# A change to a kernel

A Trainium2 kernel in raw Bass. Each change is traced through the code before it is run; then its result is given, and at the end why.

## The inputs

From the reference program:

~~~python
D_MODEL = 1024
BATCH = 1
SEQ = 256
DEPTH = 2
N_HEADS = 8
N_KV_HEADS = 2
HEAD_DIM = 64
Q_PER_KV = N_HEADS // N_KV_HEADS
ATTN_WIDTH = N_HEADS * HEAD_DIM
KV_WIDTH = N_KV_HEADS * HEAD_DIM
N_BRANCH = 3
CMP_LEN = 32
CMP_STRIDE = 16
CMP_HIDDEN = 128
SEL_LEN = 64
SEL_TOPK = 16
N_LOCAL_SEL = 2
WINDOW = 512
Q_BLOCK = 64
CONV_WIDTH = D_MODEL // 2
CONV_KERNEL = 31
MIX_WIDTH = ATTN_WIDTH + CONV_WIDTH
IN_WIDTH = ATTN_WIDTH + 6 * KV_WIDTH + N_HEADS * N_BRANCH + 2 * CONV_WIDTH
ROPE_THETA = 500000.0
ROPE_DIM = HEAD_DIM // 4
D_FF = 7 * D_MODEL // 2
N_EXPERTS = 8
TOP_K = 2
MOE_BLOCK = 128
EPS = 1e-6
GRID_W = 64
CTX_LEN = 256
N_MIXERS = 4
ROPE_THETA_2 = 10000.0
NEG_INF = -1e30
Q_BLOCK_2 = 128
D_FF_2 = -(-(8 * D_MODEL) // (3 * 256)) * 256
SWA_HEADS = D_MODEL // HEAD_DIM
SWA_KV_HEADS = 4
SWA_WINDOW = 128
NA_HEADS = D_MODEL // HEAD_DIM
NA_KH = 8
NA_KW = 16
NA_QCB = 16
NA_SLAB = 2 * NA_KW
POOL_WINDOWS = (2, 4, 8, 16)
POOL_GROUPS = len(POOL_WINDOWS)
def setup_inputs(seed=0):
    out = dict(first_inputs(seed))
    for name, value in second_inputs(seed + 1).items():
        if name != "x":
            out[name + "_2"] = value
    return out
def setup_inputs(seed=0):
    import zlib
    import numpy as np
    out = dict(_drawn_inputs(seed))
    spreads = {}
    factors = {'q_norm_g': 5.591,
     'k_norm_g': 4.055,
     'cmp_pos_k': 7.355,
     'conv_ln_b': 3.106,
     'b_ada_2': 6.117,
     'g_mix_2': 8.0,
     'g_ffn_2': 3.683,
     'swa_g_q_2': 8.0,
     'swa_g_k_2': 8.0,
     'swa_sink_2': 8.0,
     'na_g_q_2': 8.0,
     'na_g_k_2': 8.0,
     'na_rpb_2': 8.0}
    for name, (base, spread) in spreads.items():
        noise = np.random.default_rng([zlib.crc32(name.encode()), seed]).standard_normal(out[name].shape)
        drawn = base * np.exp(spread * noise) if base else spread * noise
        out[name] = jnp.asarray(drawn.astype(out[name].dtype))
    for name, factor in factors.items():
        out[name] = (out[name] * factor).astype(out[name].dtype)
    return out
~~~

## The kernel

This version passes the check below. Parts that the changes do not touch are left out, as marked.

~~~python
import math
from contextlib import ExitStack
import numpy as np
import concourse.bass as bass
from concourse import mybir
F32 = mybir.dt.float32
I32 = mybir.dt.int32
U32 = mybir.dt.uint32
ALU = mybir.AluOpType
ACT = mybir.ActivationFunctionType
AX = mybir.AxisListType
P = 128
S = 256
QT = S // P
D = 1024
KC = D // P
HD = 64
# ... lines 18 to 21 left out
TAPS = 31
POOL_CHANNEL = 3
CW = 512
CC = CW // P
AW = 512
COLW = 256
SLOTS = 6
FF1, FF2 = 3584, 2816
NE = 8
CAP = 96
HALVES = ((0, 512), (2048, 384))
MOE_SLOTS = 10
# ... lines 34 to 40 stand in the diff
QKV = ("c4 c0 c1 nx c2 x4 x0 kc x1 kx x2 q0 x3 c3 c5 q1 x5".split(),
       "x0 x1 nc x2 q0 x3 x4 q1 c4 x5 c5 x6 kx0 c6 kc0 x7 c7 x8 kx1 c8 kc1 x9 c9 x10 c10 c11 x11".split())
QKV_TILES = ((4, 0, 1, 2, 3, 5), tuple(range(12)))
FIRST_VALUE = (5, 8)
GW = 64
GROWS = S // GW
SKW = 127
NDR = 2 * GROWS - 1
MAGIC = 12582912.0
TWO_PI = (6.28125, 0.00193500518798828125, 3.01991598196e-7)
def constant_layout():
    at, out = 0, {}
    for name, n in (("ident", P), ("strip", 2 * STRIPS), ("ones", P), ("causal", QT * S), ("cmp", QT * NCMP), ("swa", 3 * S),
# ... lines 54 to 57 left out
def shape_constants():
# ... lines 59 to 84 left out
    put("strip", p[:, None] == 32 * (np.arange(2 * STRIPS) // 2) + np.arange(2 * STRIPS) % 2)
    return c
def free(a, dims, off=0):
    return bass.AP(tensor=a.tensor, offset=a.offset + off, ap=[list(a.ap[0])] + dims)
# ... lines 89 to 143 left out
def scalar_banks():
# ... lines 145 to 160 left out
    for l in range(2):
        for item in FRONT[l]:
            scalar() if item[0] in "qs" else vector({"kv": 2, "cols": 3, "ada": 0}.get(item, 1))
# ... lines 164 to 166 left out
    for i in range(2):
        for item in QKV[i]:
            if item[0] in "xc":
                scalar() if int(item[1:]) < FIRST_VALUE[i] else vector(1)
            elif item not in ("nc", "nx"):
# ... lines 172 to 178 left out
def build(nc, a, out):
    ctx = ExitStack()
    with ctx:
# ... lines 182 to 189 left out
        cond_raw = sem("cond_raw")
        cond_ready = sem("cond_ready")
# ... lines 192 to 215 left out
        params = sem("params")
        params_pool = sem("params_pool")
        pos_clear = sem("pos_clear")
# ... lines 219 to 269 left out
        x_loaded = sem("x_loaded")
# ... lines 271 to 301 left out
        vector_chain = sem("vector_chain")
# ... lines 303 to 312 left out
        layout, cwidth = constant_layout()
        ring = sb("ring", [P, SLOTS * 2048])
        const = sb("const", [P, cwidth])
# ... lines 316 to 337 left out
        colA = sb("colA", [P, 104])
# ... lines 339 to 341 left out
        cond = sb("cond", [P, KC * 32])
# ... lines 343 to 346 left out
        w2 = sb("w2", [P, 2 * 2 * HD])
# ... lines 348 to 366 left out
        scrap = sb("scrap", [P, 1])
# ... lines 368 to 374 left out
        def cst(name, n=P):
            at, w = layout[name]
            return const[0:n, at:at + w]
        ident = cst("ident")
        zeros = cst("before")[:, 0:1]
        xv = x[:, :].rearrange("p (t n) -> p t n", t=QT)
        xcv = xc[:, :].rearrange("p (t n) -> p t n", t=QT)
        hTv = hT[:, :].rearrange("p (k t) -> p k t", k=KC)
# ... lines 383 to 411 left out
        DOWN_PARTS = 6
# ... lines 413 to 418 left out
        condv = cond[:, :].rearrange("p (k s) -> p k s", s=32)
# ... lines 420 to 433 left out
        w2v = w2[:, :].rearrange("p (l w d) -> p l w d", l=2, w=2)
        convv = convw[:, :].rearrange("p (c n) -> p c n", c=CC)
        W = {n: a[n] for n in a}
        w_in = [W["w_in"][i] for i in range(2)]
        w_out = [W["w_out"][i] for i in range(2)]
        w_ada = [W["w_ada_2"][i] for i in range(2)]
        w_gu = [W["w_gate_up_2"][i] for i in range(2)]
        w_dn = [W["w_down_2"][i] for i in range(2)]
# ... lines 442 to 445 left out
        def ada_tile(w, n):
            group, part = divmod(n, KC // 2)
            return w[256 * part:256 * part + 256, D * group:D * group + D].rearrange("(a p) n -> p a n", p=P), ("row", D)
        stream = []
        for l in range(2):
            mods = iter(range(24))
            for item in FRONT[l]:
                if item == "ada":
                    stream.append(("tile",) + ada_tile(w_ada[l], next(mods)))
                elif item in ("w2", "cols", "ht", "gt"):
                    continue
                elif item in ("cmp0", "cmp1"):
                    w = W[("cmp_w1_k", "cmp_w1_v")[int(item[3])]][l]
# ... lines 459 to 464 left out
            if l == 0:
                stream.append(("ffn", W["ffn_w_gate"][0], W["ffn_w_up"][0], 0, W["ffn_w_down"][0], FF1 // COLW))
            else:
                stream.append(("moe",))
        stream += [("tile",) + col_tile(W["swa_w_qkv_2"][0], 256 * j) for j in QKV_TILES[0]]
        swa_o = [("tile",) + row_tile(W["swa_w_o_2"][0], t) for t in range(4)]
        ffn2 = [("ffn", w_gu[i], w_gu[i], FF2, w_dn[i], FF2 // COLW) for i in range(2)]
        stream += swa_o + [ffn2[0]] + swa_o + [ffn2[0]]
        stream += [("tile",) + col_tile(W["na_w_qkv_2"][0], 256 * j) for j in QKV_TILES[1]]
        stream += [("tile",) + row_tile(W["na_w_o_2"][0], t) for t in range(4)] + [ffn2[1]]
        ffn_plan, n = [], 0
        for item in stream:
# ... lines 477 to 506 left out
        COL = {}
        for name in ("attn_norm_g", "ffn_norm_g", "conv_b", "conv_ln_g", "conv_ln_b", "g_mix_2", "g_ffn_2"):
            n = W[name].shape[0] * W[name].shape[1] // P
            row_loads.append((rowsA[at:at + n, :], W[name].rearrange("l (k p) -> (l k) p", p=P)))
            COL[name] = at
            at += n
        row_loads.append((rowsA[at:at + 8, :], W["c_2"].rearrange("b (k p) -> (b k) p", p=P)))
        row_loads.append((rowsA[at + 8:at + 16, :], W["c_ctx_2"].rearrange("(k p) -> k p", p=P)))
        COL["cond"] = at
        loads.append((rowsB[:, :], W["b_ada_2"].rearrange("l (k p) -> (l k) p", p=P)))
        loads.append((rowsC[0:32, :], W["cmp_pos_k"].rearrange("l (i a) d -> (l i) (a d)", a=2)))
        loads.append((rowsC[32:64, :], W["cmp_pos_v"].rearrange("l (i a) d -> (l i) (a d)", a=2)))
        loads.append((rowsD[:, :], W["conv_w"].rearrange("l k c -> (l k) c")))
        for l in range(2):
            loads.append((gain1[:, 256 * l:256 * l + 64], bcast(W["q_norm_g"], 64 * l, 64)))
            for j, br in enumerate((1, 2, 0)):
                loads.append((gain1[:, 256 * l + 64 * (j + 1):256 * l + 64 * (j + 2)],
                              bcast(W["k_norm_g"], 64 * (3 * l + br), 64)))
            loads.append((w2v[:, l, 0, :], W["cmp_w2_k"][l]))
            loads.append((w2v[:, l, 1, :], W["cmp_w2_v"][l]))
        for j, name in enumerate(("swa_g_q_2", "swa_g_k_2", "na_g_q_2", "na_g_k_2")):
            loads.append((gain2[:, 64 * j:64 * j + 64], bcast(W[name], 0, 64)))
        loads.append((sink[:, :], bcast(W["swa_sink_2"], 0, 16)))
        loads.append((router[:, :].rearrange("p (k e) -> p k e", k=KC),
                      W["moe_router"][0].rearrange("(k p) e -> p k e", p=P)))
        pos_loads = [(posi[:, t:t + 1], rows(W["positions"], t * P, [[1, P], [1, 1]])) for t in range(QT)]
        pos_loads.append((posi[0:NCMP, 2:3], rows(W["positions"], 31, [[16, NCMP], [1, 1]])))
# ... lines 534 to 537 left out
            def due(name, k=1):
                seen[name] = seen.get(name, 0) + k
                return seen[name]
# ... lines 541 to 552 left out
        def value_view(b, which, kc, layer1):
            br, cols = b.v
            c = cols[which]
# ... lines 556 to 563 left out
                return bigc[:, o:o + HD]
            if b.kt == "swa_ctx":
                kc += QT
            src, o = (big, kc * 1536) if kc < QT else (bigc, (kc - QT) * 1536)
            return src[:, o + c:o + c + HD]
        @block.sync
        def _(sp):
            n = 0
            after_moe = []
            def load(n, src, kind):
                if n % SLOTS in after_moe:
                    i = after_moe.pop(after_moe.index(n % SLOTS))
# ... lines 576 to 584 stand in the diff
                    load(n, item[1], item[2])
                    n += 1
                elif item[0] == "ffn":
                    _, wg, wu, uoff, wd, groups = item
                    for g in range(groups):
                        for w, off in ((wg, 0), (wu, uoff)):
                            load(n, *col_tile(w, off + g * COLW))
                            n += 1
                    for g in range(groups):
                        load(n, *row_tile(wd, g))
                        n += 1
                else:
                    wg = W["moe_w_gate"][0].rearrange("e k f -> (e k) f")
                    wu = W["moe_w_up"][0].rearrange("e k f -> (e k) f")
                    wd = W["moe_w_down"][0].rearrange("e f n -> (e f) n")
                    with sp.Fori(0, NE) as e:
                        for m, tile in enumerate(moe_tiles):
# ... lines 602 to 609 left out
                            sp.wait_ge(slot_free[i], e * moe_uses[i] + (m // MOE_SLOTS + 1))
                            sp.dma_start(moe_view(tile), src).then_inc(tile_loaded[i], 16)
                    sp.wait_ge(slot_free[6], 1 + NE * moe_uses[6])
                    sp.dma_start(xcv, W["ctx_2"][0].rearrange("(t p) n -> p t n", p=P)).then_inc(xc_loaded, 16)
                    after_moe += range(SLOTS)
            for q in range(QT):
                sp.wait_ge(x_final, q + 1)
                sp.dma_start(out[0, q * P:q * P + P, :], xv[:, q, :]).then_inc(stored, 16)
            sp.wait_ge(stored, 16 * QT)
        @block.gpsimd
        def _(pool):
# ... lines 621 to 624 left out
            pool.wait_ge(pos_clear, 1)
# ... lines 626 to 629 left out
            for l in range(2):
                pool.wait_ge(conv_padded, l + 1)
                for k in range(TAPS):
                    wk = convv[:, POOL_CHANNEL, l * TAPS + k:l * TAPS + k + 1]
                    src = padded[:, POOL_CHANNEL, k:k + S]
                    if k == 0:
                        o = COL["conv_b"] + CC * l + POOL_CHANNEL
                        pool.tensor_scalar(y[:, POOL_CHANNEL, :], src, wk, colA[:, o:o + 1], ALU.mult, ALU.add)\
# ... lines 638 to 662 left out
            pool.dma_start(rv[:, :, 48:79], W["na_rpb_2"][0, :, 4:4 + NDR, :]).then_inc(rpb_loaded, 16)
# ... lines 664 to 687 left out
        def _(pe):
# ... lines 689 to 694 left out
                pos["tile"] += 1
                pe.wait_ge(tile_loaded[n % SLOTS], 16 * (n // SLOTS + 1 + moe_loads[n % SLOTS]))
                return slot_view(n, kind)
            def bank():
                n = pos["t"]
                pos["t"] += 1
                return pt[n % 2], bank_filled[n % 2], n // 2 + 1, bank_emptied[n % 2]
            ada_at = [0]
            def ada_tiles(count):
                for _ in range(count):
                    group, part = divmod(ada_at[0], KC // 2)
# ... lines 706 to 711 stand in the diff
                            ins = pe.matmul(mod_sums[32 * j:32 * j + 32, :], condv[:, 2 * part + k, :],
                                            w[:, k, j * COLW:j * COLW + COLW], start=(part == 0 and k == 0),
                                            stop=(part == KC // 2 - 1 and k == 1), skip_group_check=True)
                            if k == j == 0:
                                behind(ins)
                    if part == KC // 2 - 1:
                        ins.then_inc(mod_filled, 1)
                        mark_used()
                    else:
                        ins.then_inc(tile_used, 1)
            def turn_mod(n):
                pe.wait_ge(mod_row, n + 1)
                for h in range(2):
                    o = 2 * (2 * STRIPS * n + h)
                    ins = pe.matmul(free(pada[:, o:o + 1], [[4, STRIPS], [1, 2]]), modrow[:, h * P:h * P + P], cst("strip"),
# ... lines 727 to 769 left out
            def attention(batches, layer1=False, mods=0, beside=None, conv=None, behind_sums=False):
# ... lines 771 to 776 left out
                def scores(i):
# ... lines 778 to 780 left out
                    elif behind_sums:
# ... lines 782 to 808 left out
                def output(i):
# ... lines 810 to 817 left out
                    if b.gate == 0:
                        pe.matmul(po[:, 0:S], free(zeros, [[0, P]]), const[:, 0:S], start=True, stop=True)
# ... lines 820 to 885 left out
            def ffn(src, groups, fresh):
# ... lines 887 to 911 left out
                def gate_up(i):
# ... lines 913 to 919 left out
                    elif i > 3:
# ... lines 921 to 981 left out
            def gate_up(e, kind, half, release, between):
                w = HALVES[half][1]
                for kc in range(KC):
# ... lines 985 to 998 left out
                    if kc < len(between):
                        between[kc]()
# ... lines 1001 to 1026 left out
            def moe_sparse():
                for half in range(2):
                    pe.wait_ge(picked, half + 1)
                    for k in range(KC):
                        t, filled, uses, emptied = bank()
                        pe.wait_ge(emptied, uses)
                        for q in range(QT):
                            ins = pe.matmul(t[:, 0:4 * CAP], xv[:, q, k * P:k * P + P],
# ... lines 1035 to 1069 left out
            def moe_dense():
# ... lines 1071 to 1087 left out
                def blocks(e, kind, half, nth):
                    for kc in range(KC):
                        arrived(e, (kind, half, kc, 0))
                    for b in range(HALVES[half][1] // P * 4):
# ... lines 1092 to 1094 left out
                        for kc in range(KC):
                            ins = pe.matmul(into, moe_view((kind, half, kc, 0))[:, b * P:b * P + P],
                                            hTv[:, kc, :], start=(kc == 0), stop=(kc == KC - 1))
# ... lines 1098 to 1133 left out
            def turn_columns():
                pe.wait_ge(params, 16 * (1 + len(loads[0::2])))
# ... lines 1136 to 1156 left out
            def turn_heads(src, width, first, nheads, part=None):
                for q in range(QT):
                    for c4 in range(0, nheads // 2, 4) if part is None else (4 * part,):
# ... lines 1160 to 1169 left out
            def turn_ahead():
                for q in range(QT):
                    pe.wait_ge(normed, due("normed"))
                    for j in range(2):
                        t, filled, uses, emptied = bank()
                        pe.wait_ge(emptied, uses)
                        for k in range(4):
                            o = (4 * j + k) * P
                            ins = pe.matmul(t[:, k * P:k * P + P], xv[:, q, o:o + P], turner[:, q * P:q * P + P],
# ... lines 1179 to 1186 left out
            def behind_experts():
                for i in range(2):
                    tiles0, weights = pos["tile"], {}
                    pos["tile"] += len(QKV_TILES[i])
                    def project(item, ready=None):
# ... lines 1192 to 1196 left out
                        token_tile(weights[m], COLW, hTv if stream_ == "x" else hTcv, ready,
# ... lines 1198 to 1201 left out
                    for item in QKV[i][:-1]:
                        if item in ("nc", "nx"):
                            for q in range(QT):
                                turn_tokens(xcv if item == "nc" else xv, q)
                        elif item[0] in "xc":
                            if i == 0 and item == first_of["c"]:
                                project(item, lambda q: pe.wait_ge(ctx_taken, q + 1))
                            elif item == first_of["xc"[i]]:
# ... lines 1210 to 1212 left out
                        elif i == 0:
                            pe.wait_ge(heads_ready, {"kc": 1, "kx": 5, "q0": 7, "q1": 9}[item])
# ... lines 1215 to 1218 left out
                        else:
                            pe.wait_ge(heads_ready, 10 + {"q0": 2, "q1": 4, "kx0": 7, "kc0": 8, "kx1": 11, "kc1": 12}[item])
                            if item[0] == "q":
                                turn_heads(big, 3072, 0, 16, int(item[1]))
                            elif item[1] == "x":
                                turn_heads(big, 3072, 1024, 16, int(item[2]))
                            else:
                                turn_heads(bigc, 2048, 0, 16, int(item[2]))
                    pe.wait_ge(qT_ready, due("qT_ready"))
                    attention(swa_batches(False) if i == 0 else na_batches(), layer1=(i == 1),
                              beside=lambda: project(QKV[i][-1]))
                    if i == 0:
                        pe.wait_ge(heads_ready, 10)
                        turn_heads(bigc, 1536, 0, 16)
                    mixer_end(i, 0, hTv, xv)
                    if i == 0:
# ... lines 1235 to 1241 stand in the diff
                    if item == "ada":
                        ada_tiles(1)
                        continue
                    if item == "cols":
                        turn_columns()
                        continue
                    if item in ("cmp0", "cmp1"):
                        if item == "cmp0":
                            pe.wait_ge(blocks_ready, due("blocks_ready"))
                        which = int(item[3])
                        w = tile(("cmp", P))
# ... lines 1253 to 1260 left out
                        continue
                    if item == "w2":
# ... lines 1263 to 1274 left out
                        continue
                    if item in ("ht", "gt"):
                        n = 30 if item == "ht" else 24
                        if item == "ht":
# ... lines 1279 to 1283 left out
                        for part in range(2):
                            ins = transpose(t[:, part * n:part * n + n], turned_in[0:n, part * P:part * P + P], n)
                            if part == 0:
                                behind(ins)
                        ins.then_inc(filled, 1)
                        continue
# ... lines 1290 to 1293 left out
                    if item == "kv":
                        for which in range(2):
                            t, filled, uses, emptied = bank()
                            pe.wait_ge(emptied, uses)
                            for k in range(KC):
                                ins = pe.matmul(t[:, 0:S], w[:, k, which * P:which * P + P], hTv[:, k, :],
# ... lines 1300 to 1303 left out
                    elif item == "g":
                        t, filled, uses, emptied = bank()
                        pe.wait_ge(emptied, uses)
                        for k in range(KC):
                            ins = pe.matmul(t[0:n, 0:S], w[:, k, 0:n], hTv[:, k, :], start=(k == 0), stop=(k == KC - 1))
# ... lines 1309 to 1311 left out
                    elif item[0] != "u":
                        token_tile(w, n, hTv, into=qk_filled)
                    else:
                        t, filled, uses, emptied = bank()
                        pe.wait_ge(emptied, uses)
                        for q in range(QT) if fresh is not None else [None]:
# ... lines 1318 to 1320 left out
                            for h in range(2):
                                for k in range(KC):
                                    ins = pe.matmul(t[:, h * S + lo:h * S + hi], w[:, k, h * P:h * P + P], hTv[:, k, lo:hi],
# ... lines 1324 to 1366 left out
                project_out(hTv, xv, conv=True)
# ... lines 1368 to 1370 left out
                if l == 0:
                    ffn(hTv, FF1 // COLW, xv)
                else:
                    t, filled, uses, emptied = bank()
                    pe.wait_ge(emptied, uses)
                    for q in range(QT):
                        turned_half(xv, q)
                        for k in range(KC):
                            ins = pe.matmul(t[:, q * NE:q * NE + NE], hTv[:, k, q * P:q * P + P],
# ... lines 1380 to 1398 left out
                    pos.update(state[0])
                    group0[0] = state[1]
                    waited.clear()
                    waited.update(state[2])
                    with pe.If(fullest > CAP):
                        moe_dense()
                        behind_experts()
        @block.scalar
        def _(act):
            due = counter()
            act.dma_start(xv, W["x"][0].rearrange("(t p) n -> p t n", p=P)).then_inc(x_loaded, 16)
# ... lines 1410 to 1416 stand in the diff
                    act.wait_ge(x_ready, due("x_ready"))
                    act.activation(prob[:, 2048 + q * D:2048 + q * D + D], src[:, q, :], ACT.Square,
                                   accum_out=den[:, q:q + 1]).then_inc(squares, 1)
                    root(den[:, 2 + q:3 + q])
            def root(v):
                act.wait_ge(root_in, due("root_in"))
                act.activation(v, v, ACT.Sqrt).then_inc(root_out, 1)
            mods = [0]
            def mod_rows(count):
                for _ in range(count):
                    n, part = divmod(mods[0], KC // 2)
                    mods[0] += 1
                    if part == KC // 2 - 1:
# ... lines 1430 to 1515 left out
            def experts():
                X = pacc[:, 0:512]
                gate_bank = [pacc[:, 512 * i:512 * i + 512] for i in range(3)] * 2
                def expert(e, between=None):
# ... lines 1520 to 1529 left out
                    for h in range(2):
# ... lines 1531 to 1533 left out
                        if h == 0 and between is not None:
                            between()
                def context_stats():
                    act.wait_ge(xc_loaded, 16)
                    act.wait_ge(slot_free[9], 1 + NE * moe_uses[9])
                    act.activation(scrap[:, :], scrap[:, :], ACT.Sqrt)
                    for q in range(QT):
                        act.activation(prob[:, 2048 + q * D:2048 + q * D + D], xcv[:, q, :], ACT.Square,
                                       accum_out=den[:, 4 + q:5 + q]).then_inc(ctx_squared, 1)
                    for q in range(QT):
                        act.wait_ge(ctx_scaled, q + 1)
                        act.activation(den[:, 6 + q:7 + q], den[:, 6 + q:7 + q], ACT.Sqrt).then_inc(ctx_rooted, 1)
# ... lines 1546 to 1555 stand in the diff
                if l:
                    norm_stats(xv)
# ... lines 1558 to 1564 stand in the diff
                        act.wait_ge(u_ready, due("u_ready"))
                        act.activation(ug[:, 4:8, :], ug[:, 4:8, :], ACT.Sigmoid).then_inc(conv_gate, 1)
                    elif item[0] in "qs":
                        j = int(item[1])
                        act.wait_ge(qk_filled, due("qk_filled"))
                        src = pt[passing_bank()][:, :].rearrange("p (t h d) -> p t h d", t=QT, h=4)
                        if item[0] == "q":
                            act.activation(sqv[:, :, j:j + 7:2, :], src, ACT.Square).then_inc(qk_squared, 1)
                        else:
                            act.activation(sqv[:, :, 8 + 2 * j:10 + 2 * j, :], src[:, :, 0:2, :], ACT.Square)\
                               .then_inc(qk_squared, 1)
                        if item == "s1":
                            root(small[:, 64:88])
                    elif item == "w2":
                        root(small[0:NCMP, 96:98])
                    elif item == "ht":
# ... lines 1581 to 1587 left out
                for cc in range(CC):
                    ins = act.activation(hTv[:, CC + cc, :], y[:, cc, :], ACT.Silu,
                                         scale=colA[:, COL["conv_ln_g"] + CC * l + cc:COL["conv_ln_g"] + CC * l + cc + 1],
                                         bias=colA[:, COL["conv_ln_b"] + CC * l + cc:COL["conv_ln_b"] + CC * l + cc + 1])
                ins.then_inc(mixed_conv, 1)
                norm_stats(xv)
# ... lines 1594 to 1601 left out
            for i in range(2):
                if i == 0:
                    head_squares()
                norm_stats(xcv if i else xv)
# ... lines 1606 to 1609 left out
                norm_stats(xv)
                ffn(FF2 // COLW)
                if i == 0:
                    exps(swa_batches(True))
                    norm_stats(xv)
                    norm_stats(xcv)
                    ffn(FF2 // COLW)
        @block.vector
        def _(ve):
# ... lines 1619 to 1622 left out
            def link(ins):
                chain[0] += 1
                ins.then_inc(vector_chain, 1)
                ve.wait_ge(vector_chain, chain[0])
            def go(ins):
                chain[0] += 1
                ins.then_inc(vector_chain, 1)
            def settle():
                ve.wait_ge(vector_chain, chain[0])
            def tell(name, k=1):
                settle()
                ve.sem_inc(name, k)
            def bank():
                n = pos["t"]
                pos["t"] += 1
                fills[n % 2] += 1
                return pt[n % 2], bank_filled[n % 2], fills[n % 2], bank_emptied[n % 2]
# ... lines 1640 to 1644 left out
            def root():
                tell(root_in)
                ve.wait_ge(root_out, due("root_out"))
            def norm(gain, shift, dst, arrive, early=False, between=None):
                def scale(q):
                    ve.wait_ge(squares, due("squares"))
                    link(ve.tensor_scalar(den[:, q:q + 1], den[:, q:q + 1], 1.0 / D, EPS, ALU.mult, ALU.add))
                    link(ve.reciprocal(den[:, 2 + q:3 + q], den[:, q:q + 1]))
                    root()
                    ve.tensor_scalar(turner[:, q * P:q * P + P], ident, den[:, 2 + q:3 + q], None, ALU.mult)\
                      .then_inc(normed, 1)
                def take(q):
                    for j in range(2):
                        ve.wait_ge(tokens_turned, due("tokens_turned"))
                        src = pacc[:, q * D + 512 * j:q * D + 512 * j + 512].rearrange("p (k t) -> p k t", k=4)
                        if shift is None:
                            go(ve.tensor_tensor(dst[:, 4 * j:4 * j + 4, q * P:q * P + P], src,
                                                free(gain[:, 4 * j:4 * j + 1], [[1, 4], [0, P]]), ALU.mult))
                        else:
                            for k in range(4):
                                kc = 4 * j + k
                                go(ve.tensor_scalar(dst[:, kc, q * P:q * P + P], src[:, k, :], gain[:, kc:kc + 1],
                                                    shift(kc), ALU.mult, ALU.add))
                    tell(hT_ready)
                arrive(0)
                scale(0)
                if between is not None:
                    arrive(1)
                    scale(1)
                    between()
                    take(0)
                    take(1)
                    return
                if early:
                    take(0)
                arrive(1)
                if not early:
                    take(0)
                scale(1)
                take(1)
            def head_norm(z, n, gains, at, sq):
# ... lines 1686 to 1708 left out
            def attention(batches, beside=None, into=hTv, conv=None):
                last = len(batches) - 1
                def shift(i):
# ... lines 1712 to 1717 left out
                    for j in range(4):
# ... lines 1719 to 1730 left out
                        elif b.mask:
# ... lines 1732 to 1754 left out
                def shares(i):
# ... lines 1756 to 1773 left out
                    tell(prob_ready)
                def take_even(b, t_):
# ... lines 1776 to 1779 left out
                    tell(emptied)
                    if t_ + 1 < b.nkc:
                        leave_bank()
                def result(b):
# ... lines 1784 to 1792 left out
                    tell(output_taken)
# ... lines 1794 to 1801 left out
                for i, b in enumerate(batches):
# ... lines 1803 to 1812 left out
                    elif i < last:
# ... lines 1814 to 1819 left out
            def ffn(src, groups):
# ... lines 1821 to 1827 left out
                def left_sums(s1, s2, s3, s4, a11, a12, a21, a22):
                    go(ve.tensor_tensor(s1, a21, a22, ALU.add))
                    go(ve.tensor_tensor(s3, a11, a21, ALU.subtract))
                    ve.wait_ge(vector_chain, chain[0] - 1)
                    link(ve.tensor_tensor(s2, s1, a11, ALU.subtract))
                    return ve.tensor_tensor(s4, a12, s2, ALU.subtract)
                def right_sums(s1, s2, s3, s4, b11, b12, b21, b22):
                    go(ve.tensor_tensor(s1, b12, b11, ALU.subtract))
                    go(ve.tensor_tensor(s3, b22, b12, ALU.subtract))
                    ve.wait_ge(vector_chain, chain[0] - 1)
                    link(ve.tensor_tensor(s2, b22, s1, ALU.subtract))
# ... lines 1839 to 1880 left out
                tell(src_summed)
                sum_weights(1)
                sum_weights(2)
                for cc in range(2):
# ... lines 1885 to 1887 left out
                    tell(act_ready[cc])
# ... lines 1889 to 1896 left out
            def ffn_sum(dst, gates=None, apart=None):
                f = group0[0] - 1
                n0, _, _, _, groups = ffn_plan[f]
                part = DOWN_PARTS * f
                first, u2, u4, u3 = [probT[:, 512 * j:512 * j + 512] for j in range(4)]
                def add(q):
                    total = apart[q] if apart else wv[:, 0, :]
                    low, high = total[:, 0:512], total[:, 512:1024]
                    if q == 0:
                        ve.wait_ge(down_copied, f + 1)
                        ve.wait_ge(down_part, part + 2)
                        go(ve.tensor_tensor(low, first, down_bank[2][:, 0:512], ALU.add))
                        ve.wait_ge(down_part, part + 3)
                        link(ve.tensor_tensor(u2, first, down_bank[6], ALU.add))
                        ve.sem_inc(down_freed, 1)
                        ve.wait_ge(down_part, part + 4)
                        link(ve.tensor_tensor(u4, u2, down_bank[5], ALU.add))
                        ve.wait_ge(down_part, part + 5)
                        link(ve.tensor_tensor(high, u4, down_bank[3], ALU.add))
                    else:
                        ve.wait_ge(down_part, part + 6)
                        link(ve.tensor_tensor(u3, u2, down_bank[7], ALU.add))
                        go(ve.tensor_tensor(high, u3, down_bank[5], ALU.add))
                        ve.wait_ge(tile_used, n0 + 3 * groups)
                        link(ve.tensor_tensor(low, u3, down_bank[4][:, 0:512], ALU.add))
# ... lines 1922 to 1931 left out
            def context_scales():
                sc = modv[:, 0, 8:16, 1]
                link(ve.scalar_tensor_tensor(out=gsc[:, :], in0=sc, scalar=1.0, in1=gains("g_mix_2", 0),
# ... lines 1935 to 1963 left out
            def moe_sparse():
                g = colA[:, COL["ffn_norm_g"] + KC:COL["ffn_norm_g"] + 2 * KC]
                for half in range(2):
# ... lines 1967 to 1972 left out
                    tell(picked)
# ... lines 1974 to 1978 left out
                for half in range(2):
                    for k in range(KC):
# ... lines 1981 to 1984 left out
                        tell(emptied)
# ... lines 1986 to 2039 left out
            def moe_dense(after):
                ve.sem_inc(y_ready, 6 + 6 * NE)
                for e in range(0, NE, 2):
# ... lines 2043 to 2045 left out
                    tell(emptied)
# ... lines 2047 to 2090 left out
            def already(q):
                pass
            def add_rows():
                for q in range(QT):
                    ve.wait_ge(rows_back[q], 32)
                    for c in range(2):
                        w = logit[:, 66 + 2 * c + q:67 + 2 * c + q]
                        link(ve.scalar_tensor_tensor(out=xv[:, q, :], in0=big[:, (2 * q + c) * D:(2 * q + c + 1) * D],
                                                     scalar=w, in1=xv[:, q, :], op0=ALU.mult, op1=ALU.add))
# ... lines 2100 to 2113 left out
            def take_gates(second):
                for gates in (gateb[:, :], second):
                    for h in range(2):
                        t, filled, uses, emptied = bank()
                        ve.wait_ge(filled, uses)
                        go(ve.tensor_copy(gates[:, 512 * h:512 * h + 512], t[:, :]))
                        tell(emptied)
            def add_gated(dst, gates, ahead, tell_ready=True):
                def add(q):
                    half_sum(q, ahead)
                    link(ve.tensor_tensor(wv[:, 0, :], pacc[:, q * D:q * D + D], gates, ALU.mult))
                    link(ve.tensor_tensor(dst[:, q, :], dst[:, q, :], wv[:, 0, :], ALU.add))
                    if tell_ready:
                        ve.sem_inc(x_ready, 1)
                return add
            for b in range(2):
                ve.sem_inc(bank_emptied[b], 1)
# ... lines 2131 to 2136 stand in the diff
                go(ve.tensor_copy(colB[:, :], t[:, 0:96]))
                tell(emptied)
                t, filled, uses, emptied = bank()
                ve.wait_ge(filled, uses)
                go(ve.tensor_copy(colC[:, :], t[:, 0:64]))
                tell(emptied)
                t, filled, uses, emptied = bank()
                ve.wait_ge(filled, uses)
# ... lines 2145 to 2158 stand in the diff
                ve.wait_ge(positions, 16 * len(pos_loads))
                ve.wait_ge(params, 16 * (1 + len(loads[0::2])))
                ve.wait_ge(params_pool, 16 * len(loads[1::2]))
                link(ve.tensor_scalar(nsink[:, :], sink[:, :], -1.0, None, ALU.mult))
                link(ve.tensor_copy(posf[:, :], posi[:, :]))
                for s in range(3):
                    go(ve.tensor_scalar(an[:, 8 * s:8 * s + 8], cst("freq"), posf[:, s:s + 1], None, ALU.mult))
                settle()
                link(ve.tensor_scalar(kk, an, 1.0 / (2 * math.pi), MAGIC, ALU.mult, ALU.add))
                link(ve.tensor_scalar(kk, kk, -MAGIC, None, ALU.add))
                for part in TWO_PI:
                    link(ve.scalar_tensor_tensor(out=an, in0=kk, scalar=-part, in1=an, op0=ALU.mult, op1=ALU.add))
                link(ve.tensor_scalar(an, an, 3.1415925, -3.1415925, ALU.min, ALU.max))
                go(ve.tensor_copy(ang[:, 24:48], an))
                go(ve.tensor_scalar(ang[:, 48:72], an, 0.5, None, ALU.mult))
                tell(angles)
            def angles_ready():
                ve.wait_ge(sines, due("sines"))
                go(ve.tensor_copy(sin1[:, :], ang[:, 24:48]))
                link(ve.tensor_tensor(kk, ang[:, 48:72], ang[:, 48:72], ALU.mult))
                link(ve.tensor_scalar(cos1[:, :], kk, -2.0, 1.0, ALU.mult, ALU.add))
                link(ve.memset(padded[:, :, 0:TAPS - 1], 0.0))
            def gains(name, l):
                o = COL[name] + KC * l
# ... lines 2183 to 2193 stand in the diff
                def taps(count):
                    for k in range(tap_at[0], min(TAPS, tap_at[0] + count)):
                        for cc in [c for c in range(CC) if c != POOL_CHANNEL]:
                            wk = convv[:, cc, l * TAPS + k:l * TAPS + k + 1]
                            src = padded[:, cc, k:k + S]
                            if k == 0:
                                o = COL["conv_b"] + CC * l + cc
                                go(ve.tensor_scalar(y[:, cc, :], src, wk, colA[:, o:o + 1], ALU.mult, ALU.add))
                            else:
                                go(ve.scalar_tensor_tensor(out=y[:, cc, :], in0=src, scalar=wk, in1=y[:, cc, :],
                                                           op0=ALU.mult, op1=ALU.add))
                        settle()
                    tap_at[0] += count
                def take_keys_values():
                    for which in range(2):
# ... lines 2209 to 2214 left out
                        tell(emptied)
# ... lines 2216 to 2219 left out
                    tell(blocks_ready)
                def take_front(item):
                    j = int(item[-1]) if item[-1].isdigit() else 0
                    if item[0] in "qs":
# ... lines 2224 to 2236 left out
                        tell(bank_emptied[b])
# ... lines 2238 to 2242 left out
                    elif item == "w2":
                        go(ve.tensor_copy(kcm[0:NCMP, :], t[0:NCMP, 0:256]))
                    elif item[0] == "c":
                        go(ve.tensor_copy(turned_in[0:30, P * j:P * j + P], t[0:30, 0:P]))
                    elif item == "ht":
                        go(ve.tensor_copy(hid[:, 0:60], t[:, 0:60]))
                    elif item == "g":
                        go(ve.tensor_copy(turned_in[0:24, :], t[0:24, 0:S]))
                    else:
                        go(ve.tensor_copy(glog, t[:, 0:48].rearrange("p (t n) -> p t n", t=QT)))
                    tell(emptied)
                z = big[:, 0:QT * 12 * HD].rearrange("p (h d) -> p h d", d=HD)
                sq = work[:, 0:QT * 12 * HD].rearrange("p (h d) -> p h d", d=HD)
                kz = kcm[0:NCMP, 0:128].rearrange("p (h d) -> p h d", d=HD)
                TAPS_AFTER = {"kv": 4, "q0": 5, "q1": 5, "cmp0": 3, "s0": 4, "ht": 3}
# ... lines 2258 to 2263 stand in the diff
                        link(ve.tensor_tensor(padded[:, :, TAPS - 1:], ug[:, 0:4, :], ug[:, 4:8, :], ALU.mult))
# ... lines 2265 to 2271 stand in the diff
                    elif item == "cmp1":
                        tell(hidden_rows)
                    elif item == "ht":
                        tell(hidden_raw)
                    elif item == "s1":
                        r = small[:, 64:88]
                        link(ve.tensor_reduce(r, sq, AX.X, ALU.add))
                        link(ve.tensor_scalar(r, r, 1.0 / HD, EPS, ALU.mult, ALU.add))
                        link(ve.reciprocal(r, r))
                        tell(root_in)
                    elif item == "w2":
                        head_norm(kz, 2, None, 96, work[0:NCMP, 1792:1920].rearrange("p (h d) -> p h d", d=HD))
                        tell(root_in)
                    elif item == "g":
                        tell(gate_rows_in)
# ... lines 2287 to 2292 left out
                        def take_queries(q):
# ... lines 2294 to 2296 left out
                            tell(emptied)
                    elif item == "gt":
                        tell(gate_logits)
# ... lines 2300 to 2311 left out
                tell(emptied)
# ... lines 2313 to 2315 left out
                tell(emptied)
                ve.wait_ge(gates_sigmoid, due("gates_sigmoid"))
                ve.sem_inc(qT_ready, 1)
                def conv_beside(i):
# ... lines 2320 to 2324 left out
                    elif i == CONV_SUMS[0]:
# ... lines 2326 to 2331 left out
                    elif i == CONV_SUMS[1]:
# ... lines 2333 to 2336 left out
                    elif i == CONV_SUMS[1] + 1:
# ... lines 2338 to 2350 left out
                norm(gains("ffn_norm_g", l), None, hTv, add_sum(xv, 1), early=True)
                if l == 0:
                    ffn(hTv, FF1 // COLW)
                else:
# ... lines 2355 to 2358 left out
                    tell(emptied)
# ... lines 2360 to 2404 left out
            def modulated(i, which, s, name, dst, arrive, early=False, between=None):
                sc = modv[:, i, 8 * (3 * which + 1):8 * (3 * which + 2), s]
                link(ve.scalar_tensor_tensor(out=gsc[:, :], in0=sc, scalar=1.0, in1=gains(name, i),
                                             op0=ALU.add, op1=ALU.mult))
                norm(gsc, lambda kc: modv[:, i, 8 * 3 * which + kc, s:s + 1], dst, arrive, early, between)
            stats = [0]
            def take_heads(i, item):
# ... lines 2412 to 2416 left out
                if m >= FIRST_VALUE[i]:
# ... lines 2418 to 2420 left out
                    tell(emptied)
# ... lines 2422 to 2433 left out
                tell(bank_emptied[b])
# ... lines 2435 to 2448 left out
            def heads_evac(nheads, dst, off=0, part=None):
                for q in range(QT):
                    for c4 in range(0, nheads // 2, 4) if part is None else (4 * part,):
# ... lines 2452 to 2456 left out
                        tell(emptied)
# ... lines 2458 to 2465 left out
            def ahead():
                sc = modv[:, 1, 8:16, 0]
                link(ve.scalar_tensor_tensor(out=gsc[:, :], in0=sc, scalar=1.0, in1=gains("g_mix_2", 1),
# ... lines 2469 to 2476 left out
                for q in range(QT):
                    for j in range(2):
                        t, filled, uses, emptied = bank()
                        ve.wait_ge(filled, uses)
                        for k in range(4):
                            kc = 4 * j + k
                            go(ve.tensor_scalar(hTv[:, kc, q * P:q * P + P], t[:, k * P:k * P + P],
                                                gsc[:, kc:kc + 1], modv[:, 1, kc, 0:1], ALU.mult, ALU.add))
                        tell(emptied)
            for i in range(2):
# ... lines 2487 to 2491 left out
                def take_next(item):
# ... lines 2493 to 2495 left out
                    elif item[0] == "q":
                        heads_evac(16, qTv, part=int(item[1]))
                    else:
                        heads_evac(4 if i == 0 else 16, kTv, S if item[1] == "c" else 0, int(item[2]) if i else None)
                    if item == ("q1", "kc1")[i]:
                        tell(qT_ready)
# ... lines 2502 to 2508 left out
                if i == 0:
# ... lines 2510 to 2512 left out
                    modulated(0, 0, 0, "g_mix_2", hTv, already, between=lead)
                else:
                    modulated(1, 0, 1, "g_mix_2", hTcv, context_ended, between=lead)
# ... lines 2516 to 2520 left out
                if i == 0:
                    attention(swa_batches(False), beside=lambda: take_heads(i, QKV[i][-1]))
                    heads_evac(16, qTv)
                    tell(qT_ready)
                    sums = wv[:, 0, :], big[:, 0:1024]
                    end = mixer_end(0, 0, xv, hTv, apart=sums)
# ... lines 2527 to 2530 left out
                    def add_x():
                        for q in range(QT):
                            link(ve.tensor_tensor(sums[q], sums[q], wv[:, 1, :], ALU.mult))
                            link(ve.tensor_tensor(xv[:, q, :], xv[:, q, :], sums[q], ALU.add))
# ... lines 2535 to 2537 left out
                else:
                    attention(na_batches(), beside=lambda: take_heads(i, QKV[i][-1]))
                    end = mixer_end(1, 0, xv, hTv)
# ... lines 2541 to 2545 left out
def kernel(**inputs):
# ... lines 2547 to 2551 left out
    laid["shape_constants"] = shape_constants()
# ... lines 2553 to 2559 left out
~~~

## The check

Each version is built for the chip and then run in the instruction-level simulator with its race detector on. The run must end, and the outputs must be finite and agree with the reference within bounds. A version can fail by a data race, a semaphore race, a deadlock, NaN or inf, wrong values, a read of memory that it has not written, or a refusal by the build. The simulator fills memory that was never written with NaN and refuses most reads of bytes that still belong to an earlier tile.

## Change 1, to the kernel above

~~~diff
--- before.py
+++ after.py
@@ -34,7 +34,7 @@
 MODS_EARLY = 12
 STRIPS = 4
 CONV_SUMS = (5, 9)
-FRONT = ("ada ada cols u0 ada u1 ada u2 ada u3 ada kv ada ada q0 ada q1 ada cmp0 s0 cmp1 ada ht s1 w2 g ada gt".split(),
+FRONT = ("u0 ada u1 ada cols u2 ada ada u3 ada ada kv ada q0 ada q1 ada cmp0 s0 ada cmp1 ada ht s1 w2 g ada gt".split(),
          "u0 ada u1 ada u2 ada u3 ada kv ada ada q0 ada ada q1 ada cmp0 s0 ada cmp1 ada ht s1 w2 g ada gt".split())
 IN_TILE = {"q0": (0, 256), "q1": (256, 256), "kv": (512, 256), "s0": (768, 256), "s1": (1024, 256), "g": (1280, 24),
            "u0": (1304, 256), "u1": (1560, 256), "u2": (1816, 256), "u3": (2072, 256)}
@@ -576,9 +576,12 @@
                     sp.wait_ge(slot_free[i], 1 + NE * moe_uses[i])
                 if n >= SLOTS:
                     sp.wait_ge(tile_used, n - SLOTS + 1)
-                if n == 2:
+                if n == 3:
                     for dst, small_src in loads[0::2]:
                         sp.dma_start(dst, small_src).then_inc(params, 16)
+                if n == 5:
+                    sp.dma_start(const[:, P + 2 * STRIPS:cwidth], W["shape_constants"][:, P + 2 * STRIPS:cwidth])\
+                        .then_inc(params, 16)
                 sp.dma_start(slot_view(n, kind), src).then_inc(tile_loaded[n % SLOTS], 16)
             for item in stream:
                 if item[0] == "tile":
@@ -706,6 +709,8 @@
                     ada_at[0] += 1
                     if part == 0 and group:
                         turn_mod(group - 1)
+                    if part == group == 0:
+                        pe.wait_ge(cond_ready, due("cond_ready"))
                     w = tile(("row", D))
                     for k in range(2):
                         for j in range(STRIPS):
@@ -1235,7 +1240,6 @@
                         pe.wait_ge(qT_ready, due("qT_ready"))
                         attention(swa_batches(True), behind_sums=True)
                         mixer_end(0, 1, mixed, xcv, beside=turn_ahead)
-            pe.wait_ge(cond_ready, due("cond_ready"))
             for l in range(2):
                 fresh = xv
                 for item in FRONT[l]:
@@ -1410,7 +1414,6 @@
             act.dma_start(const[:, 0:P + 2 * STRIPS], W["shape_constants"][:, 0:P + 2 * STRIPS]).then_inc(ident_loaded, 16)
             for dst, src in row_loads[0::2]:
                 act.dma_start(dst, src).then_inc(rows_loaded, 16)
-            act.dma_start(const[:, P + 2 * STRIPS:cwidth], W["shape_constants"][:, P + 2 * STRIPS:cwidth]).then_inc(params, 16)
             def norm_stats(src):
                 act.activation(scrap[:, :], scrap[:, :], ACT.Sqrt)
                 for q in range(QT):
@@ -1546,10 +1549,10 @@
                 with act.Fori(0, NE - 1) as e:
                     expert(e)
                 expert(NE - 1, context_stats)
+            act.wait_ge(x_loaded, 16)
+            norm_stats(xv)
             act.wait_ge(cond_raw, due("cond_raw"))
             act.activation(condv[:, :, 0:2], condv[:, :, 0:2], ACT.Silu).then_inc(cond_ready, 1)
-            act.wait_ge(x_loaded, 16)
-            norm_stats(xv)
             for l in range(2):
                 lead = FRONT[l].index("u0")
                 mod_rows(FRONT[l][:lead].count("ada"))
@@ -1558,7 +1561,7 @@
                 for item in FRONT[l][lead:]:
                     if item == "ada":
                         mod_rows(1)
-                    elif item == "u1" and l == 0:
+                    elif item == "u2" and l == 0:
                         act.wait_ge(angles, due("angles"))
                         act.activation(ang[:, 24:72], ang[:, 24:72], ACT.Sin).then_inc(sines, 1)
                     elif item == "u3":
@@ -2131,6 +2134,7 @@
             link(ve.memset(posi[:, :], 0))
             link(ve.memset(scrap[:, :], 1.0))
             ve.sem_inc(pos_clear, 1)
+            link(ve.memset(cond[:, :], 0.0))
             def take_columns():
                 t, filled, uses, emptied = bank()
                 ve.wait_ge(filled, uses)
@@ -2145,14 +2149,14 @@
                 go(ve.tensor_copy(convv, t[:, :].rearrange("p (c n) -> p c n", c=CC)[:, :, 0:2 * TAPS]))
                 tell(emptied)
             ve.sem_inc(x_ready, QT)
-            t, filled, uses, emptied = bank()
-            ve.wait_ge(filled, uses)
-            go(ve.tensor_copy(colA[:, :], t[:, 0:104]))
-            link(ve.memset(cond[:, :], 0.0))
-            go(ve.tensor_copy(free(condv[:, 0, 0:1], [[1, 2], [32, KC]]),
-                              t[:, COL["cond"]:COL["cond"] + 16].rearrange("p (s k) -> p s k", s=2)))
-            tell(emptied)
-            tell(cond_raw)
+            def take_rows():
+                t, filled, uses, emptied = bank()
+                ve.wait_ge(filled, uses)
+                go(ve.tensor_copy(colA[:, :], t[:, 0:104]))
+                go(ve.tensor_copy(free(condv[:, 0, 0:1], [[1, 2], [32, KC]]),
+                                  t[:, COL["cond"]:COL["cond"] + 16].rearrange("p (s k) -> p s k", s=2)))
+                tell(emptied)
+                tell(cond_raw)
             ve.wait_ge(ident_loaded, 16)
             an, kk = ang[:, 0:24], ang[:, 72:96]
             def make_angles():
@@ -2183,11 +2187,8 @@
                 return colA[:, o:o + KC]
             for l in range(2):
                 lead = FRONT[l].index("u0")
-                def columns_and_lead():
-                    take_columns()
                 if l == 0:
-                    norm(gains("attn_norm_g", 0), None, hTv, already, between=columns_and_lead)
-                    make_angles()
+                    norm(gains("attn_norm_g", 0), None, hTv, already, between=take_rows)
                 else:
                     norm(gains("attn_norm_g", 1), None, hTv, ffn_sum(xv))
                 tap_at = [0]
@@ -2258,6 +2259,10 @@
                 for item in FRONT[l][lead:]:
                     if item == "ada":
                         continue
+                    if item == "cols":
+                        take_columns()
+                        make_angles()
+                        continue
                     if item == "kv":
                         take_keys_values()
                         ve.wait_ge(conv_gate, due("conv_gate"))
@@ -2265,7 +2270,7 @@
                         ve.sem_inc(conv_padded, 1)
                     else:
                         take_front(item)
-                    if item == "u2" and l == 0:
+                    if item == "u3" and l == 0:
                         angles_ready()
                     if item == "u3":
                         tell(u_ready)
~~~

### Trace

1. The hunks in order:
- `FRONT[0]` starts with `u0`, and `cols` moves behind `u1`. This touches tile slots, `pt` banks and ada counts.
- SP issues `loads[0::2]` at n == 3 and the rest of `const` at n == 5 (`params`).
- PE waits on `cond_ready` at the first ada tile instead of before the layer loop.
- ACT loses the `const` DMA.
- ACT runs `norm_stats(xv)` (`scrap`, `prob`, `den`) before the `cond_raw` wait and the Silu. The Sin moves from `u1` to `u2`.
- DVE clears `cond` early. The colA bank is taken in `take_rows`, which runs as `between` of the first norm.
- DVE runs `take_columns` and `make_angles` at `cols`, and `angles_ready` at `u3`.

2. `FRONT[0]` counts. The old ada total is 2 before `u0`, one after each of u0 to u3 (6), two after kv (8), then q0, q1, cmp1 and g (12). The new one is u0 1, u1 2, u2 4, u3 6, kv 7, q0 8, q1 9, s0 10, cmp1 11, g 12. That equals `MODS_EARLY = 12`. The stream is built from the same list and skips `cols`, so slots follow PE order: n=0 u0, n=1 ada, n=2 u1, n=3 ada, n=4 u2, n=5 ada. The counts agree.

3. Banks. PE's transpose of rowsA is in lines left out. DVE's first `bank()` is now in `take_rows`, still its first one, so colA is use 0 (pt[0]). Then u0 is pt[1], u1 is pt[0], cols is pt[1], pt[0], pt[1], and u2 is pt[0]. `scalar_banks` walks `FRONT` with `"cols": 3` and `"ada": 0`, the same sequence. DVE's loop meets u0, u1, cols, u2 in that order. PE's u1 needs pt[0] emptied twice: once from `ve.sem_inc(bank_emptied[b], 1)`, once from the `tell(emptied)` in `take_rows`. It closes.

4. SP and `params`. Does any of the new DMAs sit behind a wait that needs it? `if n >= SLOTS` blocks only from n = 6, so the DMAs at n = 3 and n = 5 issue freely. The total stays `16 * (1 + len(loads[0::2]))`, which both `turn_columns` and `make_angles` wait for in full. The first part of `const`, with `ident` and `strip`, still arrives under `ident_loaded`, and `turn_mod` needs only `strip`. No printed consumer before `cols` reads beyond that part.

5. `cond_ready` on PE. `if part == group == 0` holds for `ada_at` 0 only, so one `due` is used, against one increment from ACT. ACT posts it after `cond_raw`, which DVE tells in `take_rows`, after `scale(1)`. Can this be a cycle? `scale(0)` needs `squares`, which ACT now posts before waiting on `cond_raw`. ACT's `root` needs `root_in`, told by `scale`. Then come `scale(1)`, `take_rows`, the Silu, and PE's first ada after u0. u0 needs `normed`, given by both scales, and later `hT_ready` from `take`, which follows `take_rows`. `take_rows` needs only PE's earlier transpose of the rows. There is no cycle. The old order, Silu first, would have needed `cond_raw` before `squares`; both sides moved together.

6. `take_rows` contents. `link(ve.memset(cond[:, :], 0.0))` runs at DVE's start and waits for its own completion, so the later strided copy into `condv` follows it. `tell(emptied)` settles both copies. `take(0)` then reads `gains("attn_norm_g", 0)`, a view of colA written before that settle. It closes.

7. Angles. DVE at `cols`: `make_angles` tells `angles`. ACT reaches `u2` after two `mod_rows(1)`; neither of these has part 3, the one that finishes a group. The Sin posts `sines`, and DVE waits for it after `take_front("u3")`. PE's u2 and u3 do not wait for Sin in the printed lines. `padded[:, :, 0:TAPS - 1]` is cleared at u3, before kv writes the rest and posts `conv_padded`. It closes.

8. ACT's new first compute. The new order is:
`act.wait_ge(x_loaded, 16)`
`norm_stats(xv)`
and `norm_stats` opens with `act.activation(scrap[:, :], scrap[:, :], ACT.Sqrt)`. Who writes `scrap` before, and what orders it? The only printed initial write is DVE's `link(ve.memset(scrap[:, :], 1.0))`. `link` makes DVE wait for itself; it tells ACT nothing. `x_loaded` is posted by ACT's own DMA of `x`, issued with no wait on DVE. The `ident_loaded` and `rows_loaded` DMAs have no DVE ancestor either.

9. Is there another edge? `ve.sem_inc(pos_clear, 1)` follows the memset, but its printed waiter is `pool.wait_ge(pos_clear, 1)`, on GpSimd. `x_ready` is posted by DVE after the memset, yet in `norm_stats` the wait on it stands inside `for q`, after the scrap activation. In the old order, `act.wait_ge(cond_raw, due("cond_raw"))` came first, and `cond_raw` was told by DVE after the memset, so it ordered this access too. The move removed that edge. ACT's opening is printed in full up to `norm_stats`; lines 1430 to 1515 are left out, and the printed lines around them are the bodies of helpers, so a top-level wait there is not shown.

10. Consequence. The access reads and writes `[P, 1]` of `scrap` on ScalarE while VectorE's memset writes the same bytes, with no semaphore between. The Trainium skill's architecture overview says that engines run in parallel and synchronize only through semaphores. In time the memset very probably lands well before a 1 MiB load does, so NaN in `scrap` is unlikely, and nothing printed takes a result from `scrap`. A race detector that asks for an ordering edge still flags the pair.

11. Other first accesses of that `norm_stats`: the Square on `xv` has `x_loaded` in front, `den` is written through `accum_out` before DVE reads it behind `squares`, and `prob` has no printed earlier user. These are clean.

12. Weighing. Bank order, ada counts, `params` and the conditioning handshake all close. The one open fault is the unordered `scrap` pair, DVE memset against ACT's Sqrt; it holds on every schedule, because no printed edge exists. The forecast is a data race on `scrap`, at the start of the kernel. The remaining doubt is an ACT wait in the lines left out.

Verdict before the run: it fails with a data race (chance of passing: 14 in 100).

### Result

The version failed with a data race.

~~~text
RaceCondition: Single-core race (core 0)
READ(scrap) without proper synchronization with prior op WRITE(scrap) which is DVE instruction #2, but this READ is only synchronized with DVE instructions through #0.
Prior Instruction I-20447 : DVE Memset wait:S[vector_chain]>=1 out=[dt.float32@scrap_set:[[1, 128], [1, 1]]] mode=Const constant=1065353216  update:S[vector_chain]++1
Current Instruction I-19097 : ACT Activation wait:S[x_loaded]>=16 out=[dt.float32@scrap_set:[[1, 128], [1, 1]]] in=[dt.float32@scrap_set:[[1, 128], [1, 1]], 0, 1, 0] func=ActivationFunctionType.Sqrt 
~~~

## Trying a fix

Steps 8 to 10 found this fault: the message's DVE Memset of `scrap` is instruction #2, the ACT Sqrt is ordered only through #0, and its sole wait is `x_loaded` at 16. ACT needs an edge posted after that memset; `pos_clear` already is one.

~~~diff
--- before.py
+++ after.py
@@ -1551,4 +1551,5 @@
                 expert(NE - 1, context_stats)
             act.wait_ge(x_loaded, 16)
+            act.wait_ge(pos_clear, 1)
             norm_stats(xv)
             act.wait_ge(cond_raw, due("cond_raw"))
~~~

`link` holds DVE until the memset has completed, and only then comes `ve.sem_inc(pos_clear, 1)`, so ACT's Sqrt is now ordered. A second waiter beside GpSimd's consumes no count, and DVE reaches the increment without needing ACT, so no cycle arises. The early norm stays ahead of the Silu. What remains is a fault that the first one hid, likely in left-out lines around the moved `cols` or the Sin; the printed handshakes close. Chance of passing: 82 in 100.

The patched version passed the check.

The run confirms that the missing edge was the fault and that nothing hidden behind it fails the check; the patched version was not run on a chip. The patch cures the fault with a real edge. It gives up only ACT's freedom to start `norm_stats(xv)` before DVE's memsets ahead of `pos_clear` end; the change stays whole. Another place is `norm_stats`, with its first `x_ready` wait moved ahead of the `scrap` activation.

## Why change 1 failed

The deciding rule, from the Trainium skill's architecture overview, is that engines are ordered only through semaphores. Before the change the `cond_raw` wait ahead of `norm_stats(xv)` gave that order, as a side effect of guarding `condv`.

The disorder is real on a chip too, but the printed uses of `scrap` feed no result, and the memset likely lands long before the 1 MiB load of `x`.

The trace in hindsight. The forecast was right. Steps 8 and 9 decided it: they named the `scrap` pair, the missing edge from DVE and the wait that the move took away.

The ada counts (12 in both orders) and the bank sequence recount correctly.

The result settles the doubt about an ACT wait in the left-out lines: none there ordered this read. The patched version, which adds only the `pos_clear` wait, agrees with the closings in steps 2 to 7 as far as the simulator goes. Step 3 rested on the unprinted PE transpose of the rows.

To carry over. When a block on one engine is moved ahead of a semaphore wait, list every buffer the block touches, scratch operands of dummy instructions included, and check that each conflicting access on another engine (a write to what the block reads or writes, or a read of what it writes) is still ordered by a wait that remains or is added.
